# A change to a kernel

A Trainium2 kernel in raw Bass. Each change is traced through the code before it is run; then its result is given, and at the end why.

## The inputs

From the reference program:

~~~python
D_MODEL = 1024
BATCH = 1
SEQ = 256
DEPTH = 1
SSD_EXPAND = 2
D_INNER = SSD_EXPAND * D_MODEL
SSD_HEAD_DIM = 64
SSD_HEADS = D_INNER // SSD_HEAD_DIM
SSD_GROUPS = 8
SSD_STATE = 128
SSD_CONV = 5
SSD_CHUNK = 128
CONV_DIM = D_INNER + 2 * SSD_GROUPS * SSD_STATE
ATTN_HEAD_DIM = 64
ATTN_Q_HEADS = D_MODEL // ATTN_HEAD_DIM
ATTN_KV_HEADS = 4
ATTN_WIDTH = ATTN_Q_HEADS * ATTN_HEAD_DIM
KV_WIDTH = ATTN_KV_HEADS * ATTN_HEAD_DIM
WINDOW = 128
BLOCK = 128
N_BUCKETS = 32
MAX_DISTANCE = 128
D_FF = 4 * D_MODEL
EPS = 1e-6
IN_SPLITS = (D_INNER, CONV_DIM, 2 * SSD_HEADS, ATTN_WIDTH, KV_WIDTH, KV_WIDTH, 2 * D_MODEL)
N_IN = sum(IN_SPLITS)
GRID_W = 64
N_HEADS = 8
HEAD_DIM = 64
ATTN_WIDTH_2 = N_HEADS * HEAD_DIM
CONV_WIDTH = D_MODEL // 2
CONV_K = 3
WIN_ROWS_MAX = 8
WIN_COLS = 16
Q_COL_BLOCK = 16
KEY_COL_SPAN = 32
D_FF_2 = 4 * D_MODEL
NEG_INF = -1e30
PROJ_SPLITS = [ATTN_WIDTH_2, ATTN_WIDTH_2, ATTN_WIDTH_2, CONV_WIDTH, CONV_WIDTH, CONV_WIDTH, D_MODEL]
def setup_inputs(seed=0):
    out = dict(first_inputs(seed))
    for name, value in second_inputs(seed + 1).items():
        if name != "x":
            out[name + "_2"] = value
    return out
def setup_inputs(seed=0):
    import zlib
    import numpy as np
    out = dict(_drawn_inputs(seed))
    spreads = {}
    factors = {'attn_sink': 8.0,
     'norm1_g_2': 4.884,
     'q_norm_g_2': 64.0,
     'k_norm_g_2': 64.0,
     'norm2_g_2': 35.408,
     'rpb_2': 8.0}
    for name, (base, spread) in spreads.items():
        noise = np.random.default_rng([zlib.crc32(name.encode()), seed]).standard_normal(out[name].shape)
        drawn = base * np.exp(spread * noise) if base else spread * noise
        out[name] = __import__('jax').numpy.asarray(drawn.astype(out[name].dtype))
    for name, factor in factors.items():
        out[name] = (out[name] * factor).astype(out[name].dtype)
    return out
~~~

## The kernel

This version passes the check below. Parts that the changes do not touch are left out, as marked.

~~~python
from contextlib import ExitStack
import concourse.bass as bass
from concourse import mybir
F32 = mybir.dt.float32
F32R = mybir.dt.float32r
ALU = mybir.AluOpType
ACT = mybir.ActivationFunctionType
AX_X = mybir.AxisListType.X
P = 128
TOK = 256
RT = TOK // P
D = 1024
EPS = 1e-6
NEG = -1e30
D_INNER = 2048
HEADS = 32
GROUPS = 8
PER_GROUP = HEADS // GROUPS
GW = D_INNER // GROUPS
# ... lines 20 to 25 left out
HD = 64
# ... lines 27 to 33 left out
GRID_W = 64
# ... lines 35 to 59 left out
S_WO2 = 111
S_MI2 = 115
S_MO2 = 131
SLOTS = 147
# ... lines 64 to 70 stand in the diff
    PARAM_AT[_name] = (sum(w for n, w in PARAMS[:len(PARAM_AT)]), _width)
PARAM_COLS = sum(w for _, w in PARAMS)
STRETCHES = [
    ("q", S_Q, "feat", 4), ("kv", S_KV, "kv", 2), ("dt", S_DT, "dt", 1), ("xbc", S_XBC, "feat", 16),
# ... lines 75 to 94 left out
def build(nc, w_stream, w_dt, x_in, params_in, table_in, onehot_in, gate_bias_in, post_in, rpb_in,
# ... lines 96 to 98 left out
    with ctx:
        base = (nc.sbuf_base + 31) // 32 * 32
        def at(name, shape, offset, dt=F32):
            return nc.alloc_sbuf_tensor_at(name, shape, dt, offset=base + offset)
# ... lines 103 to 106 left out
        def param(name):
            first, width = PARAM_AT[name]
            return params[:, first:first + width]
        ident = param("ident")
        flip = param("flip")
        tri = param("tri").rearrange("p (m k) -> p m k", m=4)
        gain = param("gain").rearrange("p (n k) -> p n k", n=4)
        ssd_gain = param("ssd_gain")
        conv_w = param("conv_w").rearrange("p (t k) -> p t k", t=CONV_TAPS)
        conv_b = param("conv_b")
# ... lines 117 to 122 stand in the diff
            for s in shape[1:]:
                n *= s
            start = (top[0] + 31) // 32 * 32
            top[0] = start + 4 * n
            return at(name, shape, start)
        a_pos = scratch("a_pos", [P, 2 * HEADS])
        neg_sink = scratch("neg_sink", [P, Q_HEADS])
        dt = scratch("dt", [P, RT, 2 * HEADS])
        adt = scratch("adt", [P, RT, 2 * HEADS])
        sums = scratch("sums", [P, 4, HEADS])
# ... lines 133 to 135 left out
        row_scale = scratch("row_scale", [P, 3, 2])
        soft = scratch("soft", [P, 2, 6, 4])
        gstat = scratch("gstat", [P, 3, RT * GROUPS])
        hstat = scratch("hstat", [P, 3, 2 * RT * HEADS2])
        y_off = scratch("y_off", [P, RT, GW])
        junk = at("junk", [P, GW], 157760)
        assert top[0] <= 83968, top[0]
        ht_hi = at("ht_hi", [P, 8, TOK], 83968, F32R)
        ht_lo = at("ht_lo", [P, 8, TOK], 92160, F32R)
        ot_hi = at("ot_hi", [P, 8, TOK], 100352, F32R)
        ot_lo = at("ot_lo", [P, 8, TOK], 108544, F32R)
        x = at("x", [P, RT, D], 100352)
# ... lines 148 to 152 left out
        xtok = at("xtok", [P, RT, D_INNER], 159584)
# ... lines 154 to 160 left out
        prob_t1 = [at(f"prob_t1_{i}", [P, RT, 4, P], 124928 + 4096 * i) for i in range(2)]
        onehot = at("onehot", [33, REL_W], 133120)
        table = at("table", [33, Q_HEADS], 135168)
# ... lines 164 to 172 stand in the diff
        yt_lo = at("yt_lo", [P, 16, TOK], 133120, F32R)
        ff_hi = at("ff_hi", [P, 32, TOK], 116736, F32R)
        ff_lo = at("ff_lo", [P, 32, TOK], 149504, F32R)
# ... lines 176 to 194 left out
        ps = ctx.enter_context(nc.psum_tensor("ps", [P, 8, 512], F32))
        def sem(name):
            return ctx.enter_context(nc.semaphore(name))
        landed = [sem(f"piece_landed{i}") for i in range(RAW_RING)]
        hi_ready, lo_ready, piece_done = sem("hi_ready"), sem("lo_ready"), sem("piece_done")
        filled = [sem(f"bank_filled{b}") for b in range(8)]
        drained = [sem(f"bank_drained{b}") for b in range(8)]
        act_chain, dve_chain = sem("act_chain"), sem("dve_chain")
        x_landed = [sem(f"x_landed{r}") for r in range(RT)]
        params_landed, rel_landed = sem("params_landed"), sem("rel_landed")
        row_one, rel_saved, bias1_landed = sem("row_one"), sem("rel_saved"), sem("bias1_landed")
        pads_zero, a_ready = sem("pads_zero"), sem("a_ready")
        ssq_ready, meansq_ready, root_ready = sem("ssq_ready"), sem("meansq_ready"), sem("root_ready")
        hn_ready, turned_hi, x_ready = sem("hn_ready"), sem("turned_hi"), sem("x_ready")
        dt_neg, dt_exp, adt_ready, state_scaled = sem("dt_neg"), sem("dt_exp"), sem("adt_ready"), sem("state_scaled")
# ... lines 210 to 220 stand in the diff
        bias2_landed, bias2_masked = sem("bias2_landed"), sem("bias2_masked")
        hsq_copied, hsum_ready, hmean_ready, hroot_ready, qk_normed = (
            sem("hsq_copied"), sem("hsum_ready"), sem("hmean_ready"), sem("hroot_ready"), sem("qk_normed"))
        tap2_ready, conv2_ready, co_hi_ready, co_ready = (
            sem("tap2_ready"), sem("conv2_ready"), sem("co_hi_ready"), sem("co_ready"))
        scale_ready, wide_ready, row_ready = sem("scale_ready"), sem("wide_ready"), sem("row_ready")
        out_saved = sem("out_saved")
        uses, fills, where = [0] * 8, [0] * 8, {}
        def ready(eng, key):
            eng.wait_ge(*where[key][2])
        def emptied(eng, key):
            eng.wait_ge(drained[where[key][0]], where[key][1] + 1)
        def drain_of(key):
            return drained[where[key][0]], 1
# ... lines 235 to 238 left out
        def _(pe):
            def claim(key, b):
                if uses[b]:
                    pe.wait_ge(drained[b], uses[b])
                where[key] = [b, uses[b], None]
                uses[b] += 1
            def fill_of(key):
                b = where[key][0]
                fills[b] += 1
                where[key][2] = (filled[b], fills[b])
                return filled[b], 1
# ... lines 250 to 260 left out
            def stream(s):
                name, form, chunk, part, opens, closes = slots[s]
                hi, lo = w_hi[s % SPLIT_RING], w_lo[s % SPLIT_RING]
                pe.wait_ge(lo_ready, s + 1)
                if form == "acc":
                    a_hi, a_lo = gathered[name]
                    for n in range(2):
                        for r in range(RT):
# ... lines 269 to 277 left out
                            if closes and b < 3:
                                ins.then_inc(*fill_of((name, n, r)))
# ... lines 280 to 296 left out
                for half in range(2):
# ... lines 298 to 321 left out
                    elif closes:
                        ins.then_inc(*fill_of(key))
                if closes:
                    pair[0] ^= 1
            def turn_pairs(name, source, count, first=0):
                for j in range(first, first + count):
# ... lines 328 to 335 left out
                    ins.then_inc(*fill_of(key))
# ... lines 337 to 351 left out
            def scores(name, a, q_tile, k_tile, rows, n=4):
                for h in range(4):
# ... lines 354 to 360 left out
                    if h % 2:
                        ins.then_inc(*fill_of(key))
            def prob_turn(name, a, half, logit):
# ... lines 364 to 372 left out
                ins.then_inc(*fill_of(key))
            def values1(a):
# ... lines 375 to 381 left out
                ins.then_inc(*fill_of(("a1o", a)))
            def values2(a):
                claim(("a2o", a), 7)
                emptied(pe, ("a2p", a, 1))
                for place, h in enumerate(HEAD_ORDER):
                    head = 4 * (a % 2) + h
# ... lines 388 to 392 left out
                ins.then_inc(*fill_of(("a2o", a)))
            def conv_turn(c):
                pe.wait_ge(conv_silu, c + 1)
                for r in range(RT):
# ... lines 397 to 402 left out
                    ins.then_inc(*fill_of(key))
            def decay_sums():
                claim("sums", 7)
                pe.wait_ge(adt_ready, 1)
                for i, (m, c, d) in enumerate(((1, 0, 1), (0, 1, 0), (3, 1, 1), (2, 0, 0))):
                    ins = pe.matmul(ps[:, 7, i * HEADS:i * HEADS + HEADS], tri[:, m],
                                    adt[:, c, d * HEADS:d * HEADS + HEADS], start=True, stop=True)
                ins.then_inc(*fill_of("sums"))
# ... lines 411 to 423 stand in the diff
                for i in range(RT):
                    ins = pe.matmul(ps[:, 7, i * GW:i * GW + GW], btok[:, 1 - i, g * P:g * P + P],
                                    x_state[:, i, :], start=True, stop=True)
                ins.then_inc(*fill_of(("state", g)))
# ... lines 428 to 436 stand in the diff
                    ins = pe.matmul(ps[:, 7, c * P:c * P + P], bc[:, g, c * P:c * P + P],
                                    bc[:, 8 + g, c * P:c * P + P], start=True, stop=True)
                ins.then_inc(*fill_of(("cb", g)))
            def ssd_across(g):
                emptied(pe, ("state", g))
                claim(("off", g), 7)
                for i in range(RT):
                    ins = pe.matmul(ps[:, 7, i * GW:i * GW + GW], bc[:, 8 + g, i * P:i * P + P],
                                    state[:, i, :], start=True, stop=True)
                ins.then_inc(*fill_of(("off", g)))
            pe.wait_ge(params_landed, 16)
            norm_turn(0)
            for s in range(SLOTS):
                name, form, chunk, part, opens, closes = slots[s]
# ... lines 451 to 473 left out
                if s == 0:
# ... lines 475 to 477 left out
                    pe.matmul(ps[0:Q_HEADS, 4, :], table[:, :], onehot[:, :], start=True,
                              stop=True).then_inc(*fill_of("rel"))
# ... lines 480 to 485 left out
                if 0 <= s - 7 < 8:
# ... lines 487 to 493 left out
                    scores("a1", s - 7, lambda h: q_t[:, 4 * (g // 2) + h, :],
                           lambda h: k_t[:, g // 2, :], lambda h: slice(e * HD, e * HD + HD))
                if 0 <= s - 9 < 8:
# ... lines 497 to 502 stand in the diff
                    if s == 25:
                        pe.wait_ge(conv_silu, 8)
                    ssd_decay(s - 25, 0)
                    ssd_decay(s - 25, 1)
                    ssd_cb(s - 25)
                    ssd_decay(s - 25, 2)
                    ssd_decay(s - 25, 3)
                if 0 <= s - 26 < GROUPS:
# ... lines 511 to 521 left out
                if s == S_Q2 + 1:
# ... lines 523 to 526 left out
                    ins.then_inc(*fill_of("scale"))
# ... lines 528 to 576 left out
        def _(act):
            chain = [0]
            def link(ins):
                chain[0] += 1
                ins.then_inc(act_chain, 1)
                act.wait_ge(act_chain, chain[0])
            def split_hi(s):
# ... lines 584 to 586 left out
                act.activation(w_hi[s % SPLIT_RING][:, 0:width(s)], raw[s % RAW_RING][:, 0:width(s)],
                               ACT.Copy).then_inc(hi_ready, 1)
# ... lines 589 to 629 left out
            def prob_out(name, a, half, prob_t):
                key = (name + "p", a, half)
                ready(act, key)
                act.activation(prob_t[a % 2][:, :, 2 * half:2 * half + 2, :],
                               ps[:, 6 + half, :].rearrange("p (j h i) -> p j h i", j=2, h=2),
                               ACT.Copy).then_inc(*drain_of(key))
            def feed_forward(name, c):
                first = 8 * (name == "mi2") + c
                for half in range(2):
# ... lines 639 to 642 left out
                    act.activation(ff_tmp[half][:, :], ps[:, bank(key), :], ACT.Relu).then_inc(*drain_of(key))
                for half in range(2):
                    act.wait_ge(square_ready, 2 * first + half + 1)
                    act.activation(ff_hi[:, 4 * c + 2 * half:4 * c + 2 * half + 2, :],
                                   ff_tmp[half][:, :].rearrange("p (a b) -> p a b", a=2),
                                   ACT.Copy).then_inc(ff_hi_ready, 1)
# ... lines 649 to 657 left out
            for s in range(SLOTS):
                if s + AHEAD < SLOTS:
                    split_hi(s + AHEAD)
                name, form, chunk, part, opens, closes = slots[s]
                if s == 0:
                    ready(act, "rel")
                    act.activation(rel_row[:, :], ps[0:Q_HEADS, 4, :], ACT.Copy).then_inc(*drain_of("rel"))
                if s == 1:
                    act.activation(a_pos[:, :], param("a_log"), ACT.Exp).then_inc(a_ready, 1)
                if name == "q" and closes:
                    for half in range(2):
                        ready(act, ("q", chunk, half))
                        f = 4 * chunk + 2 * half
                        act.activation(q_t[:, f:f + 2, ::-1],
                                       ps[:, bank(("q", chunk, half)), :].rearrange("p (a b) -> p a b", a=2),
                                       ACT.Copy).then_inc(*drain_of(("q", chunk, half)))
                if name == "kv" and closes:
                    for half, dest in enumerate((k_t, v_tok)):
                        ready(act, ("kv", 0, half))
                        act.activation(dest[:, :, :],
                                       ps[:, bank(("kv", 0, half)), :].rearrange("p (a b) -> p a b", a=2),
                                       ACT.Copy).then_inc(*drain_of(("kv", 0, half)))
# ... lines 680 to 691 left out
                if name == "xbc" and closes:
# ... lines 693 to 700 left out
                    for half in range(2):
                        key = ("xbc", c, half)
                        ready(act, key)
                        act.activation(conv_in[k][:, 2 * half:2 * half + 2, PAD:PAD + TOK],
                                       ps[:, bank(key), :].rearrange("p (a b) -> p a b", a=2),
                                       ACT.Copy).then_inc(*drain_of(key))
# ... lines 707 to 712 left out
                if s >= 11 and (s - 11) % 2 == 0 and (s - 11) // 2 < 6:
# ... lines 714 to 719 left out
                    act.activation(dest, ps[:, 4, :], ACT.Copy).then_inc(*drain_of(("turn", c, 0)))
                if 0 <= s - 10 < 8:
# ... lines 722 to 724 left out
                    ready(act, ("a1o", a))
                    act.activation(ot_hi[e * HD:e * HD + HD, 4 * (g // 2):4 * (g // 2) + 4, r * P:r * P + P],
                                   ps[e * HD:e * HD + HD, 7, :].rearrange("p (h i) -> p h i", h=4),
                                   ACT.Copy).then_inc(ot_hi_ready, 1)
                if 0 <= s - 9 < 8:
                    prob_out("a1", s - 9, 0, prob_t1)
                    prob_out("a1", s - 9, 1, prob_t1)
                if s == 8:
# ... lines 733 to 738 stand in the diff
                        ready(act, key)
                        act.activation(zg[:, r, chunk * 512:chunk * 512 + 512], ps[:, bank(key), :],
                                       ACT.Silu).then_inc(*drain_of(key))
                if 0 <= s - 26 < GROUPS:
                    key = ("state", s - 26)
                    ready(act, key)
                    act.activation(state[:, :, :], ps[:, 7, :].rearrange("p (a b) -> p a b", a=2),
                                   ACT.Copy).then_inc(*drain_of(key))
                if 0 <= s - 25 < GROUPS:
                    for u in range(4):
                        key = ("decay", 4 * (s - 25) + u)
                        ready(act, key)
                        act.activation(decay[u][:, :, :],
                                       ps[:, 5 + u % 2, :].rearrange("p (h l) -> p h l", h=4),
                                       ACT.Exp).then_inc(*drain_of(key))
# ... lines 754 to 764 left out
                if s == S_GATE + 7:
# ... lines 766 to 768 left out
                    act.activation(gates[:, :, :], gates[:, :, :], ACT.Sigmoid).then_inc(gate_ready, 1)
# ... lines 770 to 790 left out
                if name in ("q2", "k2") and closes:
# ... lines 792 to 794 left out
                    for r in range(RT):
# ... lines 796 to 802 left out
                        act.activation(ff_tmp[0][:, :], ps[:, bank(key), :],
                                       ACT.Square, scale=scale).then_inc(*drain_of(key))
# ... lines 805 to 807 left out
                if name == "v2" and closes:
                    for r in range(RT):
                        ready(act, ("v2", 0, r))
                        act.activation(v2[:, r, :], ps[:, bank(("v2", 0, r)), :],
                                       ACT.Copy, scale=row_scale[:, 0, r:r + 1]).then_inc(*drain_of(("v2", 0, r)))
                if s == 93:
                    for j in range(4):
                        key = ("qk", j)
                        ready(act, key)
                        act.activation(qk2_t[:, 2 * j:2 * j + 2, ::-1 if j < 2 else 1],
                                       ps[:, bank(key), :].rearrange("p (a b) -> p a b", a=2),
                                       ACT.Copy, scale=qk_gain[:, j // 2:j // 2 + 1]).then_inc(*drain_of(key))
                if 0 <= s - 95 < 4:
                    exps(s - 95, logit2, 8, False)
                if 0 <= s - 97 < 4:
# ... lines 823 to 825 left out
                    act.activation(o2_hi[:, 2 * g:2 * g + 2, r * P:r * P + P],
                                   ps[:, 7, 0:2 * P].rearrange("p (h i) -> p h i", h=2),
                                   ACT.Copy).then_inc(ot_hi_ready, 1)
# ... lines 829 to 836 left out
                if s == S_CH2 + 4:
                    act.wait_ge(conv2_ready, 1)
                    act.activation(co_hi[:, :, :], acc2[:, :, :], ACT.Copy).then_inc(co_hi_ready, 1)
# ... lines 840 to 856 left out
        def _(dve):
            chain = [0]
            def link(ins):
                chain[0] += 1
                ins.then_inc(dve_chain, 1)
                dve.wait_ge(dve_chain, chain[0])
# ... lines 863 to 897 left out
            def mix_lo(j):
                for q in range(4):
# ... lines 900 to 902 left out
                    dve.tensor_tensor(ht_lo[:, 2 * q:2 * q + 2, :],
                                      ps[:, bank(key), :].rearrange("p (a b) -> p a b", a=2),
                                      ht_hi[:, 2 * q:2 * q + 2, :].bitcast(F32),
                                      ALU.subtract).then_inc(*drain_of(key))
            def post_norm(name, which):
                for i in range(4):
# ... lines 909 to 919 left out
                    dve.tensor_tensor(hn[:, r, cols], ps[:, i, :], g_post[:, which, cols],
                                      ALU.mult).then_inc(*drain_of((name, n, r)))
# ... lines 922 to 926 left out
                for n in range(2):
                    for r in range(RT):
                        cols = slice(n * 512, n * 512 + 512)
                        emptied(dve, (name, n, r))
                        dve.scalar_tensor_tensor(x[:, r, cols], hn[:, r, cols], rstd[:, r:r + 1],
                                                 x[:, r, cols], ALU.mult, ALU.add).then_inc(x_ready, 1)
            def add_residual(name):
                for n in range(2):
                    for r in range(RT):
# ... lines 936 to 943 left out
                        ins.then_inc(*drain_of((name, n, r)))
            def softmax_max(name, a, logit, bias, sink):
# ... lines 946 to 948 left out
                for half in range(2):
                    key = (name + "s", a, half)
                    ready(dve, key)
                    dve.scalar_tensor_tensor(logit[k][:, 2 * half:2 * half + 2, :],
                                             ps[:, 4 + half, :].rearrange("p (h j) -> p h j", h=2),
                                             HD ** -0.5, bias(half), ALU.mult,
                                             ALU.add).then_inc(*drain_of(key))
# ... lines 956 to 963 left out
                dve.tensor_tensor(soft[:, k, 2, :], soft[:, k, 1, :], sink,
                                  ALU.subtract).then_inc(negmax_ready, 1)
# ... lines 966 to 1011 left out
                            ins.then_inc(conv_tapped, 1)
            def per_head(values, count, first=None):
                return values.unsqueeze(2).to_broadcast([P, count, HD])
# ... lines 1015 to 1020 stand in the diff
                    link(dve.tensor_tensor(v, v, per_head(param("d_skip")[:, 4 * g:4 * g + 4], 4), ALU.mult))
                dve.tensor_tensor(xtok[:, :, cols], ps[:, 4, :].rearrange("p (c f) -> p c f", c=2),
                                  xtok[:, :, cols], ALU.add).then_inc(*drain_of(("y", g)))
            def ssd_masks(g):
                ready(dve, ("cb", g))
                for d in range(2):
                    ins = dve.tensor_tensor(cb_mask[:, d], ps[:, 7, 0:2 * P].rearrange("p (c l) -> p c l", c=2),
                                            tri[:, d].unsqueeze(1).to_broadcast([P, RT, P]), ALU.mult)
                ins.then_inc(*drain_of(("cb", g)))
                emptied(dve, ("cb", g))
# ... lines 1031 to 1041 stand in the diff
                for i in range(RT):
                    ins = dve.tensor_tensor(y_off[:, i].rearrange("p (h d) -> p h d", h=PER_GROUP),
                                            ps[:, 7, i * GW:i * GW + GW].rearrange("p (h d) -> p h d", h=PER_GROUP),
                                            per_head(sums[:, i, 4 * g:4 * g + 4], 4), ALU.mult)
                ins.then_inc(*drain_of(("off", g)))
                emptied(dve, ("off", g))
                emptied(dve, ("y", g))
                link(dve.tensor_tensor(xtok[:, :, cols], xtok[:, :, cols], y_off[:, :, :], ALU.add))
# ... lines 1050 to 1053 left out
            def feed_forward(name, c):
# ... lines 1055 to 1059 left out
                for half in range(2):
                    dve.wait_ge(ff_hi_ready, 2 * first + half + 1)
                    f = 4 * c + 2 * half
                    dve.tensor_tensor(ff_lo[:, f:f + 2, :], ff_tmp[half][:, :].rearrange("p (a b) -> p a b", a=2),
                                      ff_hi[:, f:f + 2, :].bitcast(F32), ALU.subtract).then_inc(ff_ready, 1)
            def mix(j, dest, first, second):
                for n in range(2):
                    for r in range(RT):
# ... lines 1068 to 1072 left out
                        dve.tensor_tensor(own, ps[:, 2 * n + r, :], own, ALU.mult).then_inc(*drain_of(key))
                        emptied(dve, key)
                        emptied(dve, (first, n, r))
                        dve.tensor_tensor(a, a, b, ALU.add).then_inc(mixed_ready, 1)
            def gate_first(name, dest, half):
                for n in range(2):
                    for r in range(RT):
                        ready(dve, (name, n, r))
                        v = dest[:, r, half * D + n * 512:half * D + n * 512 + 512]
                        dve.tensor_tensor(v, ps[:, 2 * n + r, :], v, ALU.mult).then_inc(*drain_of((name, n, r)))
# ... lines 1083 to 1091 left out
            for s in range(SLOTS):
# ... lines 1093 to 1095 left out
                name, form, chunk, part, opens, closes = slots[s]
                if s == S_DT:
# ... lines 1098 to 1101 left out
                    ins.then_inc(*drain_of("dt"))
# ... lines 1103 to 1111 left out
                if s >= 11 and (s - 11) % 2 == 0 and (s - 11) // 2 < 6:
# ... lines 1113 to 1116 left out
                    dve.tensor_copy(dest, ps[:, 5, :]).then_inc(*drain_of(("turn", c, 1)))
                if 0 <= s - 10 < 8:
# ... lines 1119 to 1123 left out
                    dve.tensor_tensor(ot_lo[rows, tiles, r * P:r * P + P],
                                      ps[rows, 7, :].rearrange("p (h i) -> p h i", h=4),
                                      ot_hi[rows, tiles, r * P:r * P + P].bitcast(F32),
                                      ALU.subtract).then_inc(*drain_of(("a1o", a)))
# ... lines 1128 to 1137 left out
                    softmax_divide(s - 8, logit1, 0, True)
                if s == 9:
                    emptied(dve, "sums")
                    for i in range(2):
# ... lines 1142 to 1147 stand in the diff
                    ssd_masks(s - 25)
                    for u in range(4):
                        ssd_scale(s - 25, u)
                if 0 <= s - 26 < GROUPS:
                    ssd_gate(s - 26)
# ... lines 1153 to 1158 stand in the diff
                        v = gates[:, r, chunk * 512:chunk * 512 + 512]
                        dve.tensor_tensor(v, ps[:, bank(key), :], v, ALU.add).then_inc(*drain_of(key))
                if s == 35:
                    dve.wait_ge(gsq_ready, 16)
                    mean(GW, gstat[:, 1, :], gstat[:, 0, :]).then_inc(gmean_ready, 1)
                if s == 36:
                    dve.wait_ge(groot_ready, 1)
                    link(dve.reciprocal(gstat[:, 1, :], gstat[:, 2, :]))
# ... lines 1167 to 1174 left out
                if s == S_SO - 1:
                    dve.wait_ge(gate_ready, 1)
# ... lines 1177 to 1197 left out
                if s == S_Q2 + 1:
                    ready(dve, "scale")
                    dve.tensor_copy(scale_row[:, 0, :], ps[:, 4, 0:TOK]).then_inc(*drain_of("scale"))
                    emptied(dve, "scale")
                    link(dve.tensor_tensor(scale_row[:, 1, :], scale_row[:, 0, :], scale_row[:, 0, :], ALU.mult))
                if name in ("cb2", "cc2") and closes:
                    dest, power = (cb2, 0) if name == "cb2" else (cc2, 1)
                    for half in range(2):
                        key = (name, 0, half)
                        ready(dve, key)
                        dve.tensor_tensor(dest[:, 2 * half:2 * half + 2, :],
                                          ps[:, bank(key), :].rearrange("p (a b) -> p a b", a=2),
                                          scale_row[:, power, :].unsqueeze(1).to_broadcast([P, 2, TOK]),
                                          ALU.mult).then_inc(*drain_of(key))
                if name in ("q2", "k2") and closes:
                    part_of = 0 if name == "q2" else 1
                    for r in range(RT):
                        emptied(dve, (name, 0, r))
                        o = (2 * part_of + r) * HEADS2
                        dve.tensor_reduce(hstat[:, 0, o:o + HEADS2],
                                          ff_tmp[0][:, :].rearrange("p (h d) -> p h d", h=HEADS2), AX_X,
                                          ALU.add).then_inc(hsum_ready, 1)
                if s == S_K2 + 1:
                    dve.wait_ge(hsum_ready, 4)
                    mean(HD, hstat[:, 1, :], hstat[:, 0, :]).then_inc(hmean_ready, 1)
# ... lines 1223 to 1230 left out
                if 0 <= s - 97 < 4:
# ... lines 1232 to 1234 left out
                    dve.tensor_tensor(o2_lo[:, 2 * g:2 * g + 2, r * P:r * P + P],
                                      ps[:, 7, 0:2 * P].rearrange("p (h i) -> p h i", h=2),
                                      o2_hi[:, 2 * g:2 * g + 2, r * P:r * P + P].bitcast(F32),
                                      ALU.subtract).then_inc(*drain_of(("a2o", a)))
# ... lines 1239 to 1247 left out
                if name == "ch2" and closes:
                    emptied(dve, ("cc2", 0, 0)), emptied(dve, ("cc2", 0, 1))
                    dve.wait_ge(pads_zero, 2)
                    for half in range(2):
# ... lines 1252 to 1254 left out
                        dve.tensor_tensor(z2[:, f, 1:1 + TOK],
                                          ps[:, bank(key), :].rearrange("p (a b) -> p a b", a=2),
                                          cc2[:, f, :], ALU.mult).then_inc(*drain_of(key))
# ... lines 1258 to 1266 left out
                if s == S_CH2 + 4:
                    dve.wait_ge(co_hi_ready, 1)
                    dve.tensor_tensor(co_lo[:, :, :], acc2[:, :, :], co_hi[:, :, :].bitcast(F32),
                                      ALU.subtract).then_inc(co_ready, 1)
# ... lines 1271 to 1288 left out
        def _(pool):
# ... lines 1290 to 1297 left out
            emptied(pool, "rel")
            pool.dma_start(rel_scratch, rel_row[:, :]).then_inc(rel_saved, 16)
            pool.wait_ge(rel_saved, 16)
# ... lines 1301 to 1317 stand in the diff
                for i in range(RT):
                    pool.tensor_tensor(x_state[:, i, :].rearrange("p (h d) -> p h d", h=4),
                                       xtok[:, 1 - i, g * GW:g * GW + GW].rearrange("p (h d) -> p h d", h=4),
                                       sums[:, 2 + i, 4 * g:4 * g + 4].unsqueeze(2).to_broadcast([P, 4, HD]),
                                       ALU.mult).then_inc(x_state_ready, 1)
            pool.wait_ge(conv_silu, 8)
            pool.wait_ge(adt_ready, 1)
# ... lines 1325 to 1335 stand in the diff
                pool.dma_start(g_post[:, i, :], post_in[i].partition_broadcast(P)).then_inc(post_landed, 16)
            pool.wait_ge(piece_done, S_Q2)
            for z in (0, 1 + TOK):
# ... lines 1339 to 1353 left out
            for r in range(RT):
                v = bias2[:, r, :, :].rearrange("p h (a b) -> p (h a) b", b=GRID_W)
                pool.tensor_tensor(v, v, mask2.unsqueeze(1).to_broadcast([P, 4 * HEADS2, GRID_W]),
                                   ALU.add).then_inc(bias2_masked, 1)
def packed(inputs):
# ... lines 1359 to 1388 left out
    at = np.arange(P)
    k, l = at[:, None], at[None, :]
    col = GRID_W - 1 - at % GRID_W
    first = np.clip(col - 8, 0, GRID_W - 16)[:, None]
    cols = np.arange(GRID_W)[None, :]
    par = {
        "ident": np.eye(P), "flip": np.eye(P)[::-1], "tri": np.concatenate([k <= l, k >= l, k > l, k < l], 1),
        "gain": np.concatenate([feat(f[n]) for n in ("pre_mix_norm", "pre_mlp_norm", "norm1_g_2", "norm2_g_2")], 1),
# ... lines 1397 to 1399 left out
        "conv_w2": f["conv_w_2"].reshape(3, 4, P).transpose(2, 0, 1).reshape(P, -1),
        "qk_gain": np.stack([np.concatenate([f[n].reshape(-1)] * 2) for n in ("q_norm_g_2", "k_norm_g_2")], 1),
        "dt_bias": rows(f["dt_bias"]), "a_log": rows(f["a_log"]), "d_skip": rows(f["d_skip"]),
# ... lines 1403 to 1408 stand in the diff
    far = 8 + (np.log((np.maximum(dist, 1) / 8).astype(np.float32)) / np.float32(np.log(16.0)) * 8).astype(np.int32)
    bucket = np.where(rel > 0, 16, 0) + np.where(dist < 8, dist, np.minimum(far, 15))
    onehot = np.zeros((33, REL_W), np.float32)
    onehot[bucket, np.arange(REL_W)] = 1.0
    onehot[32] = np.where(dist > 128, NEG, 0.0)
# ... lines 1414 to 1432 left out
~~~

## The check

Each version is built for the chip and then run in the instruction-level simulator with its race detector on. The run must end, and the outputs must be finite and agree with the reference within bounds. A version can fail by a data race, a semaphore race, a deadlock, NaN or inf, wrong values, a read of memory that it has not written, or a refusal by the build. The simulator fills memory that was never written with NaN and refuses most reads of bytes that still belong to an earlier tile. The race detector takes semaphore waits and drains, with what follows from them, as order. Queue order serves between TensorE's matmuls and transposes, except in the row-tile case below; on another engine it does not order a compute instruction's write after an earlier compute instruction's read, whatever the distance. It also counts as data races, when nothing orders them, two engines on one PSUM bank and 32-partition quadrant, reads included; two matmuls from different row tiles of one tiling mode into one bank and quadrant; and two Pool instructions in which different Q7 cores both read or both write the same 16 partitions, the cores being counted from each operand's start partition. A wait on an engine's compute instruction covers its earlier compute instructions. Most reads of SBUF or PSUM bytes last written under another tensor's name are refused, padding included.

## Change 1, to the kernel above

~~~diff
--- before.py
+++ after.py
@@ -64,7 +64,7 @@
 PARAMS = [
     ("ident", P), ("flip", P), ("tri", 4 * P), ("gain", 32), ("ssd_gain", 16), ("conv_w", 5 * 32), ("conv_b", 32),
     ("conv_w2", 12), ("qk_gain", 2), ("dt_bias", 64), ("a_log", 64), ("d_skip", 32), ("sink", 16),
-    ("mask2", GRID_W),
+    ("mask2", GRID_W), ("quad", 26),
 ]
 PARAM_AT = {}
 for _name, _width in PARAMS:
@@ -117,6 +117,7 @@
         conv_w2 = param("conv_w2").rearrange("p (t k) -> p t k", t=3)
         qk_gain = param("qk_gain")
         mask2 = param("mask2")
+        quad = param("quad")
         top = [73728 + 4 * PARAM_COLS]
         def scratch(name, shape):
             n = 1
@@ -164,9 +165,16 @@
         rel_row = at("rel_row", [Q_HEADS, REL_W], 137216)
         zg = at("zg", [P, RT, D_INNER], 175968)
         gates = at("gates", [P, RT, 2 * D], 192352)
-        decay_in = [at(f"decay_in{i}", [P, PER_GROUP, P], 141376 + 2048 * i) for i in range(3)]
-        decay = [at(f"decay{i}", [P, PER_GROUP, P], 147520 + 2048 * i) for i in range(4)]
-        cb_mask = at("cb_mask", [P, 2, RT, P], 155712)
+        decay = [at(f"decay{i}", [P, PER_GROUP, P], 141376 + 2048 * i) for i in range(4)]
+        x_dt = [at(f"x_dt{i}", [P, GW], 149568 + 1024 * i) for i in range(4)]
+        cb_mask = at("cb_mask", [P, 2, RT, P], 153664)
+        adt_wide = at("adt_wide", [P, 4, 4, HEADS], 175968)
+        cum_hi = at("cum_hi", [P, 4, P], 178016, F32R)
+        cum_lo = at("cum_lo", [P, 4, P], 180064)
+        cum_sign = at("cum_sign", [P, 4, P], 182112)
+        cum = at("cum", [P, 4, P], 198496)
+        cum_l = [at("cum_l0", [P, 2, PER_GROUP, P], 194400, F32R), at("cum_l1", [P, 2, PER_GROUP, P], 202592, F32R)]
+        cum_s = [at("cum_s0", [P, 4, P], 206688, F32R), at("cum_s1", [P, 4, P], 155712, F32R)]
         state = at("state", [P, 2, GW], 208736)
         x_state = at("x_state", [P, 2, GW], 210784)
         yt_hi = at("yt_hi", [P, 16, TOK], 116736, F32R)
@@ -210,11 +218,13 @@
         negmax_ready, exp_ready, prob_ready, ot_hi_ready = (
             sem("negmax_ready"), sem("exp_ready"), sem("prob_ready"), sem("ot_hi_ready"))
         conv_tap0, conv_tapped, conv_silu = sem("conv_tap0"), sem("conv_tapped"), sem("conv_silu")
-        decay_in_ready, decay_scaled, x_state_ready = (
-            sem("decay_in_ready"), sem("decay_scaled"), sem("x_state_ready"))
+        decay_scaled, x_dt_ready, x_state_ready = sem("decay_scaled"), sem("x_dt_ready"), sem("x_state_ready")
+        adt_wide_ready, cum_hi_ready, tables_ready, cum_s_ready = (
+            sem("adt_wide_ready"), sem("cum_hi_ready"), sem("tables_ready"), sem("cum_s_ready"))
         gated, gsq_ready, gmean_ready, groot_ready, y_normed = (
             sem("gated"), sem("gsq_ready"), sem("gmean_ready"), sem("groot_ready"), sem("y_normed"))
-        gate_bias_landed, gate_ready = sem("gate_bias_landed"), sem("gate_ready")
+        gate_bias_landed, gate_bias_rest, gate_ready = (
+            sem("gate_bias_landed"), sem("gate_bias_rest"), sem("gate_ready"))
         mixed_ready, post_landed = sem("mixed_ready"), sem("post_landed")
         relu_ready, square_ready, ff_hi_ready, ff_ready = (
             sem("relu_ready"), sem("square_ready"), sem("ff_hi_ready"), sem("ff_ready"))
@@ -411,13 +421,13 @@
             def ssd_diagonal(g):
                 claim(("y", g), 4)
                 pe.wait_ge(decay_scaled, 4 * (g + 1))
+                pe.wait_ge(x_dt_ready, 4 * (g + 1))
                 for c in range(RT):
                     for h in range(PER_GROUP):
                         o = c * GW + h * HD
-                        f = g * GW + h * HD
                         for d in range(2):
                             ins = pe.matmul(ps[:, 4, o:o + HD], decay[2 * c + d][:, h, :],
-                                            xtok[:, c, f:f + HD], start=d == 0, stop=d == 1)
+                                            x_dt[2 * c + d][:, h * HD:h * HD + HD], start=d == 0, stop=d == 1)
                 ins.then_inc(*fill_of(("y", g)))
                 claim(("state", g), 7)
                 pe.wait_ge(x_state_ready, 2 * (g + 1))
@@ -428,9 +438,16 @@
             def ssd_decay(g, u):
                 i = 4 * g + u
                 claim(("decay", i), 5 + u % 2)
-                pe.wait_ge(decay_in_ready, i + 1)
-                pe.matmul(ps[:, 5 + u % 2, :], tri[:, 2 + u % 2], decay_in[i % 3][:, :, :],
+                pe.wait_ge(cum_s_ready, g + 1)
+                pe.matmul(ps[:, 5 + u % 2, :], cum_s[g % 2][:, u, :], cum_l[u // 2][:, u % 2, :, :],
                           start=True, stop=True).then_inc(*fill_of(("decay", i)))
+            def cumulate():
+                claim("cum", 5)
+                pe.wait_ge(adt_wide_ready, 1)
+                for u in range(4):
+                    ins = pe.matmul(ps[:, 5, u * P:u * P + P], adt_wide[:, u].rearrange("p q h -> p (q h)"),
+                                    tri[:, u % 2], start=True, stop=True)
+                ins.then_inc(*fill_of("cum"))
             def ssd_cb(g):
                 claim(("cb", g), 7)
                 for c in range(RT):
@@ -497,6 +514,8 @@
                     prob_turn("a1", s - 9, 1, logit1)
                 if s == 8:
                     decay_sums()
+                if s == 17:
+                    cumulate()
                 if 0 <= s - 26 < GROUPS:
                     ssd_diagonal(s - 26)
                 if 0 <= s - 25 < GROUPS:
@@ -733,6 +752,10 @@
                     ready(act, "sums")
                     act.activation(sums[:, :, :], ps[:, 7, 0:4 * HEADS].rearrange("p (a b) -> p a b", a=4),
                                    ACT.Exp).then_inc(*drain_of("sums"))
+                if s == 18:
+                    ready(act, "cum")
+                    act.activation(cum_hi[:, :, :], ps[:, 5, :].rearrange("p (u l) -> p u l", u=4),
+                                   ACT.Copy).then_inc(cum_hi_ready, 1)
                 if name == "z" and closes:
                     for r in range(RT):
                         key = ("z", chunk, r)
@@ -1015,6 +1038,7 @@
             def ssd_skip(g):
                 cols = slice(g * GW, g * GW + GW)
                 ready(dve, ("y", g))
+                dve.wait_ge(x_dt_ready, 4 * (g + 1))
                 dve.wait_ge(x_state_ready, 2 * (g + 1))
                 for c in range(RT):
                     v = xtok[:, c, cols].rearrange("p (h d) -> p h d", h=PER_GROUP)
@@ -1031,11 +1055,22 @@
             def ssd_scale(g, u):
                 c, d = u // 2, u % 2
                 emptied(dve, ("decay", 4 * g + u))
-                for h in range(PER_GROUP):
-                    col = d * HEADS + 4 * g + h
-                    ins = dve.scalar_tensor_tensor(decay[u][:, h, :], decay[u][:, h, :], dt[:, c, col:col + 1],
-                                                   cb_mask[:, d, c, :], ALU.mult, ALU.mult)
-                ins.then_inc(decay_scaled, 1)
+                dve.scalar_tensor_tensor(decay[u][:, :, :], decay[u][:, :, :], 1.0,
+                                         cb_mask[:, d, c, :].unsqueeze(1).to_broadcast([P, PER_GROUP, P]),
+                                         ALU.min, ALU.mult).then_inc(decay_scaled, 1)
+            def decay_tables():
+                dve.wait_ge(cum_hi_ready, 1)
+                dve.tensor_tensor(cum_lo[:, :, :], ps[:, 5, :].rearrange("p (u l) -> p u l", u=4),
+                                  cum_hi[:, :, :].bitcast(F32), ALU.subtract).then_inc(*drain_of("cum"))
+                link(dve.tensor_scalar(cum_sign[:, :, :], cum_hi[:, :, :].bitcast(F32), quad[:, 0:1], None, ALU.mult))
+                emptied(dve, "cum")
+                link(dve.scalar_tensor_tensor(cum[:, :, :], cum_lo[:, :, :], quad[:, 1:2], cum_sign[:, :, :],
+                                              ALU.mult, ALU.add))
+                for c in range(RT):
+                    for j in range(PER_GROUP):
+                        ins = dve.tensor_scalar(cum_l[c][:, :, j, :], cum[:, 2 * c:2 * c + 2, :],
+                                                quad[:, 2 + j:3 + j], quad[:, 6 + j:7 + j], ALU.mult, ALU.add)
+                ins.then_inc(tables_ready, 1)
             def ssd_gate(g):
                 cols = slice(g * GW, g * GW + GW)
                 ready(dve, ("off", g))
@@ -1142,6 +1177,14 @@
                         ins = dve.tensor_tensor(sums[:, 2 + i, :], sums[:, 2 + i, :],
                                                 dt[:, 1 - i, (1 - i) * HEADS:(1 - i) * HEADS + HEADS], ALU.mult)
                     ins.then_inc(state_scaled, 1)
+                if s == 16:
+                    for c in range(RT):
+                        for d in range(2):
+                            ins = dve.tensor_copy(adt_wide[:, 2 * c + d], adt[:, c, d * HEADS:d * HEADS + HEADS]
+                                                  .unsqueeze(1).to_broadcast([P, 4, HEADS]))
+                    ins.then_inc(adt_wide_ready, 1)
+                if s == 18:
+                    decay_tables()
                 if 0 <= s - 26 < GROUPS:
                     ssd_skip(s - 26)
                 if 0 <= s - 25 < GROUPS:
@@ -1153,6 +1196,8 @@
                 if name == "gate" and closes:
                     if chunk == 0:
                         dve.wait_ge(gate_bias_landed, 32)
+                    if chunk == 1:
+                        dve.wait_ge(gate_bias_rest, 32)
                     for r in range(RT):
                         key = ("gate", chunk, r)
                         ready(dve, key)
@@ -1301,17 +1346,20 @@
             pool.dma_start(bias1[:, :, :], bass.AP(tensor=rel_scratch.tensor, offset=0,
                                                    ap=[[1, P], [REL_W, Q_HEADS], [1, BIAS_W]])
                            ).then_inc(bias1_landed, 16)
-            def decay_inputs(g):
+            def decay_rows(g):
+                if g >= 2:
+                    ready(pool, ("decay", 4 * (g - 2) + 3))
+                pool.tensor_scalar(cum_s[g % 2][:, :, :], cum[:, :, :], quad[:, 10 + g:11 + g],
+                                   quad[:, 18 + g:19 + g], ALU.mult, ALU.add).then_inc(cum_s_ready, 1)
+            def step_inputs(g):
+                if g:
+                    ready(pool, ("y", g - 1))
                 for u in range(4):
-                    c, d = u // 2, u % 2
-                    i = 4 * g + u
-                    if i >= 3:
-                        ready(pool, ("decay", i - 3))
-                    col = d * HEADS + 4 * g
-                    pool.tensor_tensor(decay_in[i % 3][:, :, :],
-                                       adt[:, c, col:col + 4].unsqueeze(2).to_broadcast([P, 4, P]),
-                                       tri[:, d].unsqueeze(1).to_broadcast([P, 4, P]),
-                                       ALU.mult).then_inc(decay_in_ready, 1)
+                    c, col = u // 2, u % 2 * HEADS + 4 * g
+                    pool.tensor_tensor(x_dt[u][:, :].rearrange("p (h d) -> p h d", h=4),
+                                       xtok[:, c, g * GW:g * GW + GW].rearrange("p (h d) -> p h d", h=4),
+                                       dt[:, c, col:col + 4].unsqueeze(2).to_broadcast([P, 4, HD]),
+                                       ALU.mult).then_inc(x_dt_ready, 1)
             def state_inputs(g):
                 if g:
                     ready(pool, ("state", g - 1))
@@ -1325,11 +1373,21 @@
             pool.wait_ge(state_scaled, 1)
             for c in range(6):
                 emptied(pool, ("turn", c, 0)), emptied(pool, ("turn", c, 1))
+            pool.wait_ge(tables_ready, 1)
             for r in range(RT):
-                pool.dma_start(gates[:, r, :], gate_bias_in.partition_broadcast(P)).then_inc(gate_bias_landed, 16)
+                pool.dma_start(gates[:, r, 0:512], gate_bias_in[0:512].partition_broadcast(P)
+                               ).then_inc(gate_bias_landed, 16)
+            decay_rows(0)
             for g in range(GROUPS):
-                decay_inputs(g)
+                step_inputs(g)
                 state_inputs(g)
+                if g + 1 < GROUPS:
+                    decay_rows(g + 1)
+            pool.wait_ge(cum_s_ready, GROUPS)
+            ready(pool, ("decay", 4 * GROUPS - 1))
+            for r in range(RT):
+                pool.dma_start(gates[:, r, 512:], gate_bias_in[512:].partition_broadcast(P)
+                               ).then_inc(gate_bias_rest, 16)
             pool.wait_ge(piece_done, S_SO)
             pool.dma_start(x[:, :, :], x_in.rearrange("(r p) n -> p r n", p=P)).then_inc(post_landed, 16)
             for i in range(2):
@@ -1403,6 +1461,12 @@
         "sink": rows(f["attn_sink"]),
         "mask2": np.where((cols >= first) & (cols < first + 16), 0.0, NEG),
     }
+    q, head = at // HEADS, at % HEADS
+    place = head[:, None] % PER_GROUP == np.arange(PER_GROUP)[None]
+    group = head[:, None] // PER_GROUP == np.arange(GROUPS)[None]
+    upper = (q < 2)[:, None]
+    par["quad"] = np.concatenate([np.choose(q, [1, 0, -1, 0])[:, None], np.choose(q, [0, 1, 0, -1])[:, None],
+                                  place & upper, place & ~upper, group & ~upper, group & upper], 1)
     params = np.concatenate([np.asarray(par[n], np.float32).reshape(P, w) for n, w in PARAMS], 1)
     rel = np.arange(REL_W) - 255
     dist = np.abs(rel)
~~~

### Trace

1. The hunks in order.
 - PARAMS gains `quad` (26 columns) and a view of it.
 - SBUF: `decay` moves to 141376, `x_dt` 149568, `cb_mask` 153664, `cum_s1` 155712. `adt_wide`, `cum_hi`, `cum_lo` and `cum_sign` lie inside `zg`; `cum`, `cum_l0/1` and `cum_s0` inside `gates`. `decay_in` goes.
 - Semaphores: `decay_in_ready` goes; `x_dt_ready`, `adt_wide_ready`, `cum_hi_ready`, `tables_ready`, `cum_s_ready` and `gate_bias_rest` come.
 - PE: the diagonal reads `x_dt`; decay multiplies `cum_s` by `cum_l`; `cumulate()` uses bank 5 at s=17.
 - ACT: `cum_hi` copy at s=18.
 - DVE: an extra wait in `ssd_skip`, min and mask in `ssd_scale`, `decay_tables` at 18, `adt_wide` at 16, a wait at gate chunk 1.
 - Pool: `decay_rows`, `step_inputs`, split gate-bias DMAs.
 - Host: `quad` contents.

2. Bytes. `decay` 141376..149568, `x_dt` ..153664, `cb_mask` ..155712, `cum_s1` ..157760, where `junk` starts. In `zg` row 0: `adt_wide` 175968..178016, `cum_hi` ..180064, `cum_lo` ..182112, `cum_sign` ..184160, which are chunks 0 to 3. In `gates`: row 0 is 192352..200544, row 1 200544..208736. The first DMA pair takes 192352..194400 and 200544..202592. `cum_l0` is 194400..198496, `cum` ..200544, `cum_l1` 202592..206688, `cum_s0` ..208736. Nothing overlaps the first pair.

3. Scratch total. The old PARAMS sum is 1262 columns, the new 1288, so `top` starts at 73728 + 5152 = 78880. The visible tiles add 256+64+512+512+512+32+192+192+384+2048 = 4704, giving 83584. The assert allows 83968, so 384 bytes remain for three left-out lines (133 to 135). Their sizes are not shown; small per-row statistics would fit.

4. Algebra. With partition = 32q + head, `cumulate` gives sum over k of adt[k, head]·tri[k, l], an inclusive forward or reverse sum. `cum` is +hi, +lo, -hi, -lo for q = 0..3. For j, `cum_l` is cum·place for q<2 and place for q≥2. `cum_s` is cum·group for q≥2 and group for q<2. The product is cum(l) - cum(s) for head 4g+j. The old product of `tri[:, 2+d]` with adt·tri summed s<k≤l for d=0 and l≤k<s for d=1, the same wherever the mask keeps. Quad columns 0, 1, 2..5, 6..9, 10..17, 18..25 total 26 and match the slices.

5. Does F32R lose the sums? `cum_hi` is already F32R, and `cum_lo` is the PSUM remainder. Each is multiplied by 1, 0 or -1, so rounding `cum_l` and `cum_s` costs only the low bits of lo. Both matmul operands are F32R. Small enough.

6. Masked places. Formerly the exponent there was 0; now it is a positive sum of |adt| over as many as 127 steps, and Exp may overflow to inf. `ALU.min` with 1.0 comes first, then the zero mask, so min(inf, 1)·0 = 0 and no NaN results. Whether the drawn dt and a_log reach an exponent of 88, and whether an inf in `decay` alone is refused, is not in the printed lines. This stays open as a risk.

7. Moving dt to the other operand: `x_dt[2c+d][s, h, :] = xtok[:, c]·dt[:, c, d*32+4g+h]`; the matmul contracts over s, where dt stood before. Equal. `ssd_skip` rewrites xtok columns of g only after `x_dt_ready` 4(g+1) and `x_state_ready`. Closed.

8. Bank 5. `claim("cum", 5)` waits for the previous drain. ACT reads, then DVE waits `cum_hi_ready` before reading, so the reads do not collide. The drain is DVE's, after ACT's read. Could a conv turn on bank 5 close a cycle? ACT and DVE drain turns at s=11, 13, .., 21. At 17 the DVE takes turn 3, at 18 `cum`, at 19 turn 4. That works if PE issues turn 3 before `cumulate` in slot 17; the call is in left-out lines. In the ACT and DVE loops the turn block stands ahead of the a1o block, and the same order on PE closes it.

9. DVE chain in `decay_tables`. `cum_lo` is covered by `emptied(dve, "cum")`, `cum_sign` by link, `cum` by link before the eight `cum_l` writes. `tables_ready` is on the last of those and a wait covers earlier ones. PE reads `cum_l` after `cum_s_ready`, which Pool raises after `tables_ready`. Ordered.

10. `zg` writes. The slots by width are q 0..3, kv 4..5, dt 6, xbc 7..22, z 23..30, gate 31..38. z chunk 0 closes at 24, over `adt_wide`; PE's z fill follows `cumulate`, so its read is done. Chunk 1 at 26 covers `cum_hi`; PE passed `cum_s_ready` 1 at slot 25, hence `tables_ready`, hence every DVE read. Chunks 2 and 3 come later. Closed.

11. Earlier tenants of `zg` and `gates`. Writes now begin at slots 16 and 18, where the gate DMA used to wait for `conv_silu` 8. First attention's last softmax is slot 15 and its last values slot 17, which suits those starts if attention tiles lived there. The allocations are in left-out lines, so conv buffers there cannot be excluded, nor asserted.

12. Pool loop. g=0: rows(0), step(0), state(0), rows(1). g=1: step waits y0 (PE slot 26), state waits state 0, rows(2) waits decay 3 (slot 25). PE slot 26 needs `x_dt_ready` 4, `x_state_ready` 2, `cum_s_ready` 2, all before Pool's wait on y0. Middle, g=4: step waits y3 (slot 29), rows(5) waits decay 15 (slot 28); PE slot 30 needs `x_dt_ready` 20 and `cum_s_ready` 6. Last: step(7) waits y6 at slot 32; PE slot 33 needs `x_dt_ready` 32. No cycle. `cum_s` is double buffered, and decay 4(g-2)+3 covers the reads of the buffer it replaces.

13. The rest of the gate bias. Pool waits `cum_s_ready` 8, so its own reads of `cum` are finished, and decay 31, so PE's reads of `cum_l` and `cum_s0` are finished. DVE's gate chunk 1 closes at slot 34, while decay 31 is issued at 32 and y6 at 32: no cycle. The two DMAs share a semaphore, but the only wait is for 32, the complete count.

14. `cb_mask` reuse. `ssd_masks(g)` writes after DVE's reads for g-1; `ready(cb, g)` follows PE's diagonal(g-1), which waited `decay_scaled` 4g. `decay[u]` is rewritten by ACT after decay(g) fills, behind the same diagonal. `x_dt` is rewritten after y(g-1). All closed.

15. Operands. Pool touches only SBUF. The DVE ops have at most one PSUM input. All operands start at partition 0. `x_dt` is first written after `conv_silu` 8 and the turn drains, waits that also guarded `decay_in` in this area.

16. Weighing. Every visible access has an order. The riskiest new access is the DVE table write into `gates` at slot 18 with the later DMA over it, closed for the DMA by `ready(pool, ("decay", 4 * GROUPS - 1))` and the `cum_s_ready` wait. Residual risks are an inf in the masked half of `decay`, then hidden tenants of `gates`, then the hidden scratch lines. The forecast is a pass.

Verdict before the run: it passes the check (chance of passing: 70 in 100).

### Result

The version produced NaN or inf.

~~~text
NonfiniteError: dt.float32@ps_set+2560:[[4096, 128], [1, 512]]_acted has 954 nonfinite elements, 1.4556884765625%
~~~

## Trying a fix

Step 6 left this open. Offset 2560 is 5 · 512, so bank 5, which `decay[0]` and `decay[2]` read; 954 of 65536 `ACT.Exp` results are nonfinite there, before `ALU.min` runs. The exponent must be held to 0 before `ACT.Exp`, for bank 6 too.

~~~diff
--- before.py
+++ after.py
@@ -772,7 +772,9 @@
                         key = ("decay", 4 * (s - 25) + u)
                         ready(act, key)
-                        act.activation(decay[u][:, :, :],
-                                       ps[:, 5 + u % 2, :].rearrange("p (h l) -> p h l", h=4),
-                                       ACT.Exp).then_inc(*drain_of(key))
+                        link(act.activation(decay[u][:, :, :],
+                                            ps[:, 5 + u % 2, :].rearrange("p (h l) -> p h l", h=4),
+                                            ACT.Relu, scale=-1.0))
+                        act.activation(decay[u][:, :, :], decay[u][:, :, :],
+                                       ACT.Exp, scale=-1.0).then_inc(*drain_of(key))
                 if 0 <= s - 27 < GROUPS:
                     g = s - 27
~~~

`ACT.Relu` with scale -1.0 gives max(-x, 0), and `ACT.Exp` with scale -1.0 then gives exp(min(x, 0)), at most 1. Kept places retain their values. `link` orders the two instructions, and the drain stays on the last, so PE and DVE waits keep their meaning and no wait on another engine is added. The remaining risk is a second fault that this one hid, such as an earlier tenant of `zg` or `gates`, or a later value error. Chance of passing: 85 in 100.

The patched version passed the check.

The pass bears out that the overflow in `ACT.Exp` was the fault and that no second fault lay behind it for the check; the patched version was not run on a chip. The patch cures it: the exponent is at most 0 for all four `u`. It adds one instruction per `decay` tile on ACT, which now also waits on itself between the two. `ALU.min` with 1.0 stays, though nothing needs it.

## Why change 1 failed

The check lists "NaN or inf" as a failure, and the message shows it applied to an activation's result. Before the change `decay_in` times `tri[:, 2 + u % 2]` left exactly 0 at the masked places and a sum of negative terms elsewhere, so exp never passed 1. A chip would probably not be harmed: min(inf, 1)·0 = 0 arithmetically, and a saturated finite value gives the same.

The trace in hindsight. Step 6 reached the cause and then discounted it: "min(inf, 1)·0 = 0 and no NaN results", and "whether an inf in `decay` alone is refused, is not in the printed lines". The second did not weigh the printed check, which lists "NaN or inf" among the failures without limiting it to the outputs, and ACT writes `decay` before DVE clamps it.

The new `ALU.min` at 1.0 was itself a hint, since it is useful only if exp exceeds 1. A mean |adt| near 0.7 over the longest span of 127 terms suffices to overflow. The size of the draws was uncertain, but that argued for a lower chance than 70, and step 16 should not have ranked the inf as a mere residual.

The byte totals of steps 2 and 3 and the 1262 and 1288 columns recount correctly. Step 4's algebra is right, though it checked only the kept places.

To carry over. When a masked sum inside an exp is replaced by a difference of cumulative sums, bound the exponent at the masked places too, wherever it can grow large enough to overflow. A clamp or mask after the exp does not satisfy a check that refuses inf in intermediate results.
